# A change to a kernel

A Trainium2 kernel in Tile. Each change is traced through the code before it is run; then its result is given, and at the end why.

## The inputs

From the reference program:

~~~python
D_MODEL = 1024
BATCH = 1
SEQ = 256
DEPTH = 2
GRID_W = 64
CTX_LEN = 256
CHUNK = 64
GLA_HEADS = 4
GLA_DK = 64
GLA_DV = 128
GLA_GATE_RANK = 16
GLA_GATE_TAU = 16.0
ATT_Q_HEADS = 8
ATT_KV_HEADS = 2
ATT_HEAD_DIM = 64
ATT_GROUP = ATT_Q_HEADS // ATT_KV_HEADS
ROPE_AXIS_DIM = ATT_HEAD_DIM // 2
ROPE_THETA = 10000.0
Q_BLOCK = 128
HGRN_HEADS = 8
HGRN_DF = 128
HGRN_DV = D_MODEL // HGRN_HEADS
D_FF = ((8 * D_MODEL + 3 * 256 - 1) // (3 * 256)) * 256
EVEN_SIZES = (GLA_HEADS * GLA_DK, GLA_HEADS * GLA_DK, GLA_HEADS * GLA_DV, GLA_HEADS * GLA_DV, 2 * GLA_GATE_RANK,
              ATT_Q_HEADS * ATT_HEAD_DIM, ATT_KV_HEADS * ATT_HEAD_DIM, ATT_KV_HEADS * ATT_HEAD_DIM)
ODD_SIZES = (HGRN_HEADS * HGRN_DF,) * 3 + (HGRN_HEADS * HGRN_DV,) * 2
EVEN_MIX = GLA_HEADS * GLA_DV + ATT_Q_HEADS * ATT_HEAD_DIM
ODD_MIX = HGRN_HEADS * HGRN_DV
N_HEADS = 16
N_KV_HEADS = 4
HEAD_DIM = D_MODEL // N_HEADS
GROUP = N_HEADS // N_KV_HEADS
ROT_DIM = HEAD_DIM // 4
TOP_K = 2
def setup_inputs(seed=0):
    out = dict(first_inputs(seed))
    for name, value in second_inputs(seed + 1).items():
        if name != "x":
            out[name + "_2"] = value
    return out
def setup_inputs(seed=0):
    import zlib
    import numpy as np
    out = dict(_drawn_inputs(seed))
    spreads = {}
    factors = {'gla_b_gate': 4.051,
     'gla_out_norm': 10.73,
     'att_q_norm': 8.0,
     'att_k_norm': 8.0,
     'hgrn_lower_bounds': 7.287,
     'hgrn_out_norm': 14.629,
     'sinks_2': 8.0,
     'norm_post_mix': 3.277,
     'norm_pre_ffn': 2.768,
     'norm_post_ffn': 3.286}
    for name, (base, spread) in spreads.items():
        noise = np.random.default_rng([zlib.crc32(name.encode()), seed]).standard_normal(out[name].shape)
        drawn = base * np.exp(spread * noise) if base else spread * noise
        out[name] = jnp.asarray(drawn.astype(out[name].dtype))
    for name, factor in factors.items():
        out[name] = (out[name] * factor).astype(out[name].dtype)
    return out
~~~

## The kernel

This version passes the check below. Parts that the changes do not touch are left out, as marked.

~~~python
# ... lines 1 to 6 stand in the diff
from concourse import bass_utils, mybir
F32 = mybir.dt.float32
F32R = mybir.dt.float32r
BF16 = mybir.dt.bfloat16
I32 = mybir.dt.int32
AF = mybir.ActivationFunctionType
ALU = mybir.AluOpType
AX = mybir.AxisListType
PSUM = bass.MemoryType.PSUM
P = 128
D = 1024
KC = D // P
T = 256
FF = 2816
# ... lines 21 to 28 left out
MORE = 3
# ... lines 30 to 61 left out
def weave(*gens):
    live = list(gens)
    while live:
        for g in list(live):
            try:
                next(g)
            except StopIteration:
                live.remove(g)
class Weights:
# ... lines 71 to 78 left out
    def extend(self, pool, n):
        self.more, self.base = pool, self.ring
        self.ring += n
# ... lines 82 to 85 left out
    def add(self, key, src, pieces=None, raw=False, shape=None):
        _, kc, n = shape or src.shape
# ... lines 88 to 90 left out
        self.specs.append((key, src, kc, n))
# ... lines 92 to 94 left out
    def by_rows(self, key, src, shape=None):
        _, kc, n = shape or src.shape
        st = max(1, self.piece // n)
        if shape is None and kc * n > UNIT:
            m = UNIT // n
            for a in range(0, kc, m):
                self.by_rows(key, src[:, a:min(a + m, kc), :])
            return
        self.add(key, src, [(a, min(a + st, kc), 0, n) for a in range(0, kc, st)], shape=shape)
    def by_cols(self, key, src):
        _, kc, n = src.shape
        st = max(128, self.piece // kc // 128 * 128)
        m = UNIT // kc
        for c in range(0, n, m):
            w = min(m, n - c)
            self.add(key, src[:, :, c:c + w], [(0, kc, a, min(a + st, w)) for a in range(0, w, st)])
    def by_cols2(self, key, src, key2, src2):
        m = UNIT // src.shape[1]
        for c in range(0, src.shape[2], m):
            a = len(self.pieces)
            w = min(m, src.shape[2] - c)
            self.by_cols(key, src[:, :, c:c + w])
# ... lines 117 to 124 left out
    def _load(self, upto):
        nc = self.k.nc
        while self.loaded < len(self.specs) and self.loaded <= upto and self.loaded - self.done < self.ring:
            key, src, kc, n = self.specs[self.loaded]
# ... lines 129 to 168 left out
    def next(self, key, n=None):
        i = self.at
        while key[0] != "mod" and self.specs[self.pieces[i][0]][0][0] == "mod":
            self.k.mod_tile(*self.specs[self.pieces[i][0]][0][1:])
            i = self.at
        if i:
            s, _, raw = self.pieces[i - 1]
# ... lines 176 to 179 left out
        assert self.specs[s][0] == key, (self.specs[s][0], key)
# ... lines 181 to 183 left out
    def count(self, kn):
        i = self.at
        while kn > 0:
            k0, k1, _, _ = self.pieces[i][1]
# ... lines 188 to 190 left out
    def take(self, key, m):
        return [self.next(key, self.look + 1 - j) for j in range(m)]
class Kern:
    def __init__(self, tc, I, out, dbg=None):
        self.tc, self.nc, self.I, self.out, self.dbg = tc, tc.nc, I, out, dbg or {}
# ... lines 196 to 210 left out
    def rsqrt(self, x, n, scale, eps, pool):
# ... lines 212 to 222 left out
        for _ in range(3):
# ... lines 224 to 230 left out
    def lin_nat(self, *a, **k):
        for _ in self.g_nat(*a, **k):
            pass
    def g_nat(self, xs, tiles, key, nb, evac, tail=0):
# ... lines 235 to 243 left out
        for b in range(nb):
            ps = None
            k = 0
            while k < kn:
                if tail and b == nb - 1 and self.W.count(kn - k) <= tail:
                    break
                p = self.W.next(key)
                n = p[1][3] - p[1][2]
                ps = ps or [self.ps() for _ in tiles]
                for j, t in enumerate(tiles):
                    k2 = mms(j, t, p, k)
                k = k2
                yield
            if k < kn:
                held = self.W.take(key, self.W.count(kn - k))
                n = held[0][1][3] - held[0][1][2]
                ps = ps or [self.ps() for _ in tiles]
            for j, t in enumerate(tiles):
                if k < kn:
# ... lines 263 to 265 left out
                    if j == len(tiles) - 1:
                        self.W.prime()
                evac(b, j, ps[j][:, :n], n)
                yield
    def lin_T(self, *a, **k):
        for _ in self.g_T(*a, **k):
            pass
    def g_T(self, xs, t0, n, key, nb, evac, halves=False):
        hi, lo = xs
        cb = 0
        while cb < nb:
            (wh, wl), (k0, k1, n0, n1) = self.W.next(key)
            for c in range(0, n1 - n0, P):
# ... lines 279 to 282 left out
                    for kk in range(k1):
                        self.mm3(ps[:m, a:a + st], (wh[:, kk, c:c + m], wl[:, kk, c:c + m]),
                                 (hi[:, kk, t0 + a:t0 + a + st], lo[:, kk, t0 + a:t0 + a + st]), kk == 0, kk == k1 - 1)
                evac(cb, ps[:m, :n])
                cb += 1
                yield
    def rows3(self, ap, c0, n, r0=0, kc=KC):
        return ap[r0:r0 + kc * P, c0:c0 + n].rearrange("(k p) n -> p k n", p=P)
    def cut(self, n, st=512):
        return [(a, min(st, n - a)) for a in range(0, n, st)]
    def plan_mod(self, l, b0, b1):
        for b in range(b0, b1):
            for r in range(0, KC, 4):
                self.W.add(("mod", l, b), self.rows3(self.I["mod_w"][l], 512 * b, 512, r * P, 4), raw=True)
# ... lines 297 to 310 stand in the diff
                    for g in range(2)]
        return src
    def setup(self, const, tmp):
        nc, I = self.nc, self.I
        base = const.tile([P, NBASE], F32, name="base")
        nc.scalar.dma_start(base, I["k_base"])
        self.ident = base[:, IDENT:IDENT + P]
        self.lvl = [base[:, LVL + P * a:LVL + P * (a + 1)] for a in range(7)]
        self.sel = base[:, SEL:SEL + 2]
        va = tmp.tile([P, P], F32, name="va")
        vb = tmp.tile([P, P], F32, name="vb")
        vc = tmp.tile([P, P], F32, name="vc")
        nc.scalar.dma_start(vb[96:98, :], I["gla_b_gate"][0, 0].rearrange("(a b) -> a b", b=P))
        nc.scalar.dma_start(vb[98:100, :], I["gla_b_gate"][0, 1].rearrange("(a b) -> a b", b=P))
# ... lines 325 to 327 left out
        names = ("norm_pre_mix", "norm_pre_ffn", "norm_post_mix", "norm_post_ffn",
                 "ln_mix_g_2", "ln_mix_b_2", "ln_ffn_g_2", "ln_ffn_b_2")
        for a, n in enumerate(names):
            nc.gpsimd.dma_start(va[16 * a:16 * a + 16, :], I[n].rearrange("l (a b) -> (l a) b", b=P))
        nc.gpsimd.dma_start(vc[0:32, :], I["hgrn_lower_bounds"].rearrange("d l (a b) -> (d l a) b", b=P))
        cols = const.tile([P, 3, P], F32, name="cols")
        for a, (v, r) in enumerate(((vb, 116), (va, 128), (vc, 32))):
# ... lines 335 to 339 left out
        self.col = {n: cols[:, 1, 16 * a:16 * a + 16].rearrange("p (l a) -> p l a", l=2) for a, n in enumerate(names)}
        self.c_lb = cols[:, 2, 0:32].rearrange("p (d l a) -> p d l a", d=2, l=2)
        eps = const.tile([P, 2], F32, name="eps")
# ... lines 343 to 345 left out
        sT = const.tile([P, 8, 32], F32, name="sT")
# ... lines 347 to 349 left out
        self.mcol = [const.tile([P, 48, 2], F32, name=f"mcol{l}") for l in range(2)]
    def mod_tile(self, l, b):
        nc = self.nc
        ps = self.ps("t")
        for r in range(2):
            (w, _), _ = self.W.next(("mod", l, b))
            for q in range(4):
                nc.tensor.matmul(ps[32 * q:32 * q + 32, :], self.sT[:, 4 * r + q, :], w[:, q, :], start=r == 0, stop=r == 1)
        rt = self.rows.tile([P, 512], F32, tag="modrow", name="rt")
        nc.scalar.copy(rt, ps)
        p2 = self.ps("t")
        for c in range(4):
            nc.tensor.matmul(p2[:, 2 * c:2 * c + 2], rt[:, c * P:(c + 1) * P], self.sel, start=True, stop=True)
        nc.vector.tensor_tensor(self.mcol[l][:, 4 * b:4 * b + 4, :], p2[:, 0:8].rearrange("p (a r) -> p a r", r=2),
                                self.c_modb[:, l, 4 * b:4 * b + 4].unsqueeze(2).to_broadcast([P, 4, 2]), op=ALU.add)
    def scale_col(self, l, vec, gain, pool, name, one):
        t = pool.tile([P, 8, 2], F32, name=name)
        g = self.col[gain][:, l, :].unsqueeze(2).to_broadcast([P, 8, 2])
        m = self.mcol[l][:, vec * 8:vec * 8 + 8, :]
        self.nc.vector.scalar_tensor_tensor(t, m, 1.0 if one else 0.0, g, op0=ALU.add, op1=ALU.mult)
        return t
    def bcast_row(self, dst, cols):
        nc = self.nc
        for h in range(2):
            ps = self.ps("t")
            for c in range(4):
                nc.tensor.matmul(ps[:, c * P:(c + 1) * P], cols[:, 4 * h + c:4 * h + c + 1].to_broadcast([P, P]),
                                 self.ident, start=True, stop=True)
            nc.scalar.copy(dst[:, h * 512:(h + 1) * 512], ps)
    def to_hT(self, xn, hT, t0, nch):
        nc = self.nc
        for c2 in range(0, nch, 2):
            ps = self.ps("t")
            for c in range(2):
                for t in range(2):
                    nc.tensor.transpose(ps[:, (2 * c + t) * P:(2 * c + t + 1) * P],
                                        xn[:, t, (c2 + c) * P:(c2 + c + 1) * P], self.ident)
# ... lines 387 to 393 left out
    def rsqrt1(self, x, scale, e, tag):
# ... lines 395 to 402 left out
        for _ in range(3):
# ... lines 404 to 406 left out
    def rms_T(self, x, xn, hT, t0, A, B):
        nc, w = self.nc, self.work
        ss = w.tile([P, 1], F32, tag="ss", name="ss", bufs=4)
        nc.scalar.activation(xn, x, AF.Square, accum_out=ss)
        y = self.rsqrt1(ss, 1.0 / D, 1e-6, "n")
        nc.vector.tensor_scalar(xn[:, :512], x[:, :512], y, None, op0=ALU.mult)
        nc.scalar.activation(xn[:, 512:], x[:, 512:], AF.Copy, scale=y)
        self.tile_T(xn, hT, t0, A, B)
    def tile_T(self, xn, hT, t0, A, B):
        nc = self.nc
        for g in range(2):
            ps = self.ps("t")
            for c in range(4):
                nc.tensor.transpose(ps[:, c * P:(c + 1) * P], xn[:, (4 * g + c) * P:(4 * g + c + 1) * P], self.ident)
# ... lines 421 to 427 left out
    def post_half(self, pool, o, src, g, h, early):
# ... lines 429 to 435 left out
        if h == 0:
            e = w.tile([P, 1], F32, tag="phe", name="phe", bufs=4)
            nc.vector.tensor_scalar(e, ss, 1.0 / D, 1e-6, op0=ALU.mult, op1=ALU.add)
            early.append(e)
    def post_end(self, x, o, early):
        y = self.rsqrt1(early[2], 1.0 / D, early[1], "p")
# ... lines 442 to 444 left out
    def ffn(self, key, hT, ntok, parts, pool, ev, tail=0, halves=0):
        nc = self.nc
        nt = ntok // P
        mx = max(nf for _, nf in parts)
        for pi, (f0, nf) in enumerate(parts):
            hi = pool.tile([P, mx, ntok], F32R, tag="ffhi", name="ffhi")
            lo = pool.tile([P, mx, ntok], F32R, tag="fflo", name="fflo")
            for f in range(nf):
# ... lines 453 to 460 left out
                self.lin_T(hT, 0, ntok, key + "g", 1, ev_g, hv)
                self.lin_T(hT, 0, ntok, key + "u", 1, ev_u, hv)
            self.lin_nat((hi[:, :nf, :], lo[:, :nf, :]), list(range(nt)), key + "d", 2,
                         lambda b, j, ps, n: ev(pi, b, j, ps), tail if pi == len(parts) - 1 else 0)
# ... lines 465 to 490 left out
    def recur(self, pool, G, hpp, K, Q, f, q0, Sd, So):
# ... lines 492 to 497 left out
        while h <= P:
# ... lines 499 to 501 left out
            ps = [self.ps(self.rtag) for _ in range(hpp)]
# ... lines 503 to 533 left out
            yield
# ... lines 535 to 538 left out
    def diag_scores(self, G, hpp, NB, Sd, terms, scale):
        nc = self.nc
        ps = [self.ps(self.rtag) for _ in range(hpp)]
        for g in range(G):
            for b in range(NB):
                for e in range(hpp):
                    tt = terms(e, g, b)
                    for i, (a, r) in enumerate(tt):
# ... lines 547 to 571 left out
    def readout(self, G, hpp, s, Sd, So, Q, q0, st, v, h0, gsil, gt0):
# ... lines 573 to 575 left out
        ps = [self.ps(self.rtag) for _ in range(hpp)]
        b0 = (s * T - q0) // P
        for g in range(G):
            for it in range(2):
                for e in range(hpp):
# ... lines 581 to 583 left out
                    qi = (b0 + it) * P
# ... lines 585 to 588 left out
                    for jt in range(2):
                        nc.tensor.matmul(out, (Sd if jt == it else So)[:, e, g, b0 + jt, :], v[:, 2 * s + jt, c:c + P],
                                         start=jt == 0 and st is None, stop=jt == 1)
        ss = self.work.tile([P, 2 * NH], F32, tag="ssh", name="ssh")
        junk = self.work.tile([P, D], BF16, tag="junk", name="junk", bufs=1)
# ... lines 594 to 618 left out
        nc.scalar.activation(p[:, :n], ps, AF.Exp, bias=nb, scale=scale, accum_out=sm)
        if sink is not None:
            se = w.tile([P, 1], F32, tag="se", name="se", bufs=4)
            nc.scalar.activation(se, sink, AF.Exp, bias=nb)
            nc.vector.tensor_tensor(sm, sm, se, op=ALU.add)
        ri = w.tile([P, 1], F32, tag="ri", name="ri", bufs=4)
        nc.vector.reciprocal(ri, sm)
        nc.vector.tensor_scalar(p[:, :n], p[:, :n], ri, None, op0=ALU.mult)
        pt = self.ps("t")
        for c in range(n // P):
            nc.tensor.transpose(pt[:, c * P:(c + 1) * P], p[:, c * P:(c + 1) * P], self.ident)
        nc.scalar.copy(PT[:, :n // P, slot, :], pt[:, :n].rearrange("p (c t) -> p c t", t=P))
    def plan_even(self):
# ... lines 632 to 640 stand in the diff
            self.W.by_rows("eo", self.rows3(w, c0, 512, 0, 4))
            self.W.by_rows("eo", self.pair_rows(w, c0, 512, 512), shape=(P, 4, 512))
    def bload(self, pool, ap, n, name, eng=None):
        t = pool.tile([P, n], F32, name=name)
        (eng or self.nc.gpsimd).dma_start(t, bass.AP(tensor=ap.tensor, offset=ap.offset, ap=[[0, P], [1, n]]))
        return t
    def even_mixer(self, hT, mixT_of, xp, B2, B3):
        nc, I, tc = self.nc, self.I, self.tc
        v = nc.vector
        with ExitStack() as st:
            keep = st.enter_context(tc.tile_pool(name="ekeep", bufs=1))
            gon = self.bload(keep, I["gla_out_norm"], P, "gon")
            gqk = keep.tile([P, 640], F32, name="gqk")
# ... lines 654 to 657 left out
            rope = keep.tile([P, 2, 64], F32, name="rope")
            nc.gpsimd.dma_start(rope, I["k_rope"].rearrange("(t p) n -> p t n", p=P))
            vv = B2[:, :2048].rearrange("p (a b) -> p a b", a=4)
            gs = B2[:, 2048:].rearrange("p (a b) -> p a b", a=4)
            fg = B3[:, :2048].rearrange("p (a d b) -> p a d b", a=2, d=2)
            qr = B3[:, 2048:3072].rearrange("p (a b) -> p a b", a=2)
            kr = B3[:, 3072:].rearrange("p (a b) -> p a b", a=2)
            with tc.tile_pool(name="gtmp", bufs=2) as gt:
# ... lines 666 to 671 left out
                def ev_qk(c, ps):
                    if c < 2:
                        nc.scalar.activation(qr[:, c, :], ps, AF.Copy, scale=0.125)
                    else:
                        nc.scalar.copy(kr[:, c - 2, :], ps)
                self.lin_T(hT, 0, 512, "eqk", 4, ev_qk)
                for c in range(4):
# ... lines 679 to 689 left out
                    nc.scalar.activation(fg[:, pr, 1 - d, :], m, AF.Exp, scale=1.0 / 16.0)
            att = st.enter_context(tc.tile_pool(name="att", bufs=1))
            gp = st.enter_context(tc.tile_pool(name="gla", bufs=1))
            qk = att.tile([P, 4, 640], F32, tag="qk", name="qk")
            av = att.tile([P, 4, P], F32, name="av")
            self.lin_nat(hT, range(4), "eaq", 1, lambda b, j, ps, n: self.pair_copy(qk[:, j, :512], ps))
            def ev_kv(b, j, ps, n):
                nc.scalar.copy(qk[:, j, 512:640], ps[:, :P])
                nc.scalar.copy(av[:, j, :], ps[:, P:])
            self.lin_nat(hT, range(4), "ekv", 1, ev_kv)
            g_att = self.even_att(att, qk, av, gqk, rope, mixT_of)
            next(g_att)
            self.lin_nat(hT, range(4), "ev", 1, lambda b, j, ps, n: nc.scalar.copy(vv[:, j, :], ps))
            def ev_og(b, j, ps, n):
                nc.scalar.activation(gs[:, j, :], ps, AF.Silu)
                g = gs[:, j, :].rearrange("p (a b) -> p a b", b=P)
# ... lines 706 to 712 stand in the diff
        for pr in range(2):
            qk = xp.tile([P, 2, 1, 2, 512], F32, tag="xl", name="glaQK")
            Q, K = qk[:, 0], qk[:, 1]
            f = fg[:, pr:pr + 1]
            q1, k1 = qr[:, pr, :], kr[:, pr, :]
            v.tensor_tensor(Q[:, 0], f[:, 0], q1.unsqueeze(1).to_broadcast([P, 2, 512]), op=ALU.mult)
            nc.scalar.copy(K[:, 0], k1.unsqueeze(1).to_broadcast([P, 2, 512]))
            S = xp.tile([P, 2, 2, 1, 4, P], F32, tag="xc", name="glaS")
            Sd, So = S[:, 0], S[:, 1]
            self.diag_scores(1, 2, 4, Sd, lambda e, g, b: [(k1[e * 64:e * 64 + 64, b * P:(b + 1) * P],
                                                            q1[e * 64:e * 64 + 64, b * P:(b + 1) * P])], 2.0)
            yield
            yield from self.recur(gp, 1, 2, K, Q, f, 0, Sd, So)
            sta = self.ctx_state(gp, 1, 2, K, vv, 2 * pr)
            yield
            for s in range(2):
                self.readout(1, 2, s, Sd, So, Q, 0, sta if s else None, vv, 2 * pr, gs, 2 * s)
                c = 2 * pr
                self.to_hT(gs[:, 2 * s:2 * s + 2, c * P:(c + 2) * P], (mixT[0][:, c:c + 2], mixT[1][:, c:c + 2]), s * T, 2)
                yield
    def pair_copy(self, dst, ps):
        self.nc.scalar.copy(dst.rearrange("p (j g d) -> p g j d", g=2, d=64), ps.rearrange("p (g j d) -> p g j d", g=2, d=64))
    def even_att(self, att, qk, av, gqk, rope, mixT_of):
# ... lines 736 to 738 left out
        for t in range(4):
# ... lines 740 to 747 left out
            xp = qk[:, t, :]
            if t >= 2:
                xx = xp.rearrange("p (h i r) -> p h i r", r=2, i=32)
# ... lines 751 to 761 left out
            for j in range(4):
                nc.tensor.transpose(ps[:, j * P:(j + 1) * P], xp[:, j * P:(j + 1) * P], self.ident)
            nc.scalar.copy(qT[:, :, t * P:(t + 1) * P], ps.rearrange("p (j t) -> p j t", t=P))
            ps = self.ps("t")
            nc.tensor.transpose(ps[:, :P], xp[:, 512:640], self.ident)
            v.tensor_copy(kT[:, t * P:(t + 1) * P], ps[:, :P])
        yield
        mixT = mixT_of()
        yield mixT
        for t in range(4):
# ... lines 772 to 774 left out
            for j in range(4):
# ... lines 776 to 780 left out
                yield
# ... lines 782 to 786 left out
            hi = mixT[0][:, 4:8, t * P:(t + 1) * P]
            nc.scalar.copy(hi, pv)
            v.tensor_tensor(mixT[1][:, 4:8, t * P:(t + 1) * P], pv, hi, op=ALU.subtract)
            yield
    def plan_odd(self):
        w = self.I["odd_w_in"][0]
        for b in range(2):
            self.W.by_rows("oi", self.rows3(w, 3072 + 512 * b, 512))
        for b in range(2):
            self.W.by_rows("og", self.rows3(w, 4096 + 512 * b, 512))
        for b in range(4):
            for k, a in (("oq", 0), ("of", 1024), ("ob", 2048)):
                self.W.by_cols(k, self.rows3(w, a + 256 * b, 256))
    def odd_mixer(self, hT, mixT_of, B0, B1, out):
        nc, I, tc = self.nc, self.I, self.tc
        v = nc.vector
        with ExitStack() as st:
            keep = st.enter_context(tc.tile_pool(name="okeep", bufs=1))
            hon = self.bload(keep, I["hgrn_out_norm"], P, "hon")
            lb = keep.tile([P, 2, 2, 8], F32, name="lb")
# ... lines 807 to 810 left out
            vv = B0.rearrange("p (a b) -> p a b", a=4)
            gs = B1[:, :2048].rearrange("p (a b) -> p a b", a=2)
            K = B1[:, 2048:].rearrange("p (g d t) -> p g d t", g=2, d=2)
            self.lin_nat(hT, range(4), "oi", 2, lambda b, j, ps, n: nc.scalar.copy(vv[:, j, b * 512:(b + 1) * 512], ps))
            def ev_og(b, j, ps, n):
                g = gs[:, j, b * 512:(b + 1) * 512]
# ... lines 817 to 820 left out
            def project(r):
                q = keep.tile([P, 2, T], F32, tag="fq", name="fq", bufs=2)
                f = keep.tile([P, 2, 2, 512], F32, tag="ff", name="ff", bufs=2)
                r += [q, f]
                yield from self.g_T(hT, T, T, "oq", 2, lambda c, ps: nc.scalar.activation(q[:, c, :], ps, AF.Silu))
                for d, k in ((0, "of"), (1, "ob")):
                    yield from self.g_T(hT, 0, 512, k, 2, lambda c, ps: nc.scalar.activation(f[:, c, 1 - d, :], ps, AF.Tanh, scale=0.5))
            def recurrence(h0, q, f):
                Q = keep.tile([P, 2, 2, T], F32, tag="oQ", name="oQ")
                for g in range(2):
                    for d in range(2):
                        v.tensor_scalar(f[:, g, 1 - d, :], f[:, g, 1 - d, :], lb[:, 1, d, h0 + g:h0 + g + 1],
                                        lb[:, 0, d, h0 + g:h0 + g + 1], op0=ALU.mult, op1=ALU.add)
                        v.tensor_scalar(K[:, g, d, :], f[:, g, 1 - d, :], -1.0, 1.0, op0=ALU.mult, op1=ALU.add)
                    v.tensor_tensor(Q[:, g], f[:, g, :, T:], q[:, g, :].unsqueeze(1).to_broadcast([P, 2, T]), op=ALU.mult)
                Sd = keep.tile([P, 1, 2, 2, P], F32, tag="oSd", name="oSd")
                So = keep.tile([P, 1, 2, 2, P], F32, tag="oSo", name="oSo")
                self.diag_scores(2, 1, 2, Sd, lambda e, g, b: [(K[:, g, d, T + b * P:T + (b + 1) * P],
                                                                q[:, g, b * P:(b + 1) * P]) for d in range(2)], 1.0)
                yield
                yield from self.recur(keep, 2, 1, K, Q, f, T, Sd, So)
                sta = self.ctx_state(keep, 2, 1, K, vv, h0)
                yield
                self.readout(2, 1, 1, Sd, So, Q, T, sta, vv, h0, gs, 0)
            self.rtag = "sc"
# ... lines 846 to 859 stand in the diff
    def run(self, start="", stop=""):
        nc, tc, I = self.nc, self.tc, self.I
        with ExitStack() as es:
            const = es.enter_context(tc.tile_pool(name="const", bufs=1))
            self.work = es.enter_context(tc.tile_pool(name="work", bufs=2))
            wp = es.enter_context(tc.tile_pool(name="wring", bufs=RING, side="right"))
            sp = es.enter_context(tc.tile_pool(name="wsplit", bufs=SPLIT, side="right"))
            xp = es.enter_context(tc.tile_pool(name="xres", bufs=1))
            self.pp = {t: es.enter_context(tc.tile_pool(name="ps" + t, bufs=b, space=PSUM))
                       for t, b in (("mm", 4), ("t", 2), ("sc", 2))}
            self.W = W = Weights(self, RING, SPLIT - 1, wp, sp)
            f0 = [(0, 8), (8, 7), (15, 7)]
            f1 = [(0, 22)]
# ... lines 873 to 880 stand in the diff
            self.plan_second(0)
            self.plan_second(1)
            self.plan_moe()
            self.plan_ple(1)
            W.prefetch()
            with tc.tile_pool(name="stmp", bufs=1) as tmp:
                self.setup(const, tmp)
            def load_x():
                xc, xl = (xp.tile([P, 2, D], F32, tag=n, name=n) for n in ("xc", "xl"))
                nc.scalar.dma_start(xc, I["ctx"][0].rearrange("(t p) d -> p t d", p=P))
                nc.scalar.dma_start(xl, I["x"][0].rearrange("(t p) d -> p t d", p=P))
                return [xc[:, 0], xc[:, 1], xl[:, 0], xl[:, 1]]
            first = es.enter_context(ExitStack())
            hp = first.enter_context(tc.tile_pool(name="hp", bufs=1))
# ... lines 895 to 899 left out
            def rms4(j, x, xn, hT, A, l, vec):
                self.rms_T(x[j], xn[:, j, :], hT, j * P, A[:, :, seg[j]], self.mcol[l][:, 8 * vec:8 * vec + 8, seg[j]])
            x = load_x()
            with tc.tile_pool(name="rows", bufs=1) as self.rows:
                for b in range(4):
                    self.mod_tile(0, b)
                A1 = self.scale_col(0, 1, "norm_pre_mix", const, "A1_0", True)
                hT = new_hT(0)
                xn = big(2).rearrange("p (a b) -> p a b", a=4)
                for j in range(4):
                    rms4(j, x, xn, hT, A1, 0, 0)
                mixT = self.even_mixer(hT, lambda: new_hT(0), xp, big(2), big(3))
            if "mixT" in self.dbg:
                self.dump("mixT", mixT[0].bitcast(F32)); self.dump("mixTl", mixT[1].bitcast(F32))
# ... lines 914 to 916 left out
            g2 = self.scale_col(0, 2, "norm_post_mix", const, "g2_0", False)
            g5 = self.scale_col(0, 5, "norm_post_ffn", const, "g5_0", False)
            A2 = self.scale_col(0, 4, "norm_pre_ffn", const, "A2_0", True)
            with tc.tile_pool(name="l0g", bufs=1) as gp:
                with tc.tile_pool(name="l0o", bufs=1) as op:
                    og = op.tile([P, 4, D], F32, name="og")
                    xn = og
                    G = [op.tile([P, D], F32, name=f"G{r}") for r in range(2)]
                    for r in range(2):
                        self.bcast_row(G[r], g2[:, :, r])
                    hT = new_hT(2)
                    early = [[] for _ in range(4)]
                    def ev_o(b, j, ps, n):
                        self.post_half(op, og[:, j, :], ps, G[seg[j]], b, early[j])
                        if b == 1:
                            self.post_end(x[j], og[:, j, :], early[j])
                            rms4(j, x, xn, hT, A2, 0, 3)
                    self.lin_nat(mixT, range(4), "eo", 2, ev_o, SPLIT)
# ... lines 935 to 937 left out
                G5 = [gp.tile([P, D], F32, name=f"G5{r}") for r in range(2)]
                for r in range(2):
                    self.bcast_row(G5[r], g5[:, :, r])
                with tc.tile_pool(name="ffn0", bufs=1) as fp, tc.tile_pool(name="rows", bufs=1) as self.rows:
                    o4 = big(0).rearrange("p (a b) -> p a b", a=4)
                    early = [[] for _ in range(4)]
                    nxt = []
                    def ev0(pi, b, j, ps):
# ... lines 946 to 952 left out
                        if not nxt:
                            nxt.append(self.scale_col(1, 1, "norm_pre_mix", const, "A1_1", True))
                            nxt.append(big(1).rearrange("p (a b) -> p a b", a=4))
                            nxt.append(new_hT(2))
                        self.post_half(fp, o4[:, j, :], o, G5[seg[j]], b, early[j])
                        if b == 1:
                            self.post_end(x[j], o4[:, j, :], early[j])
                            rms4(j, x, nxt[1], nxt[2], nxt[0], 1, 0)
                    self.ffn("f0", hT, 512, f0, fp, ev0, SPLIT, 2)
                    hT = nxt[2]
            for j, n in ((0, "x_ctx0"), (2, "x_lat0")):
                for t in range(2):
                    self.dump(n, x[j + t], lambda d: d[:, t, :])
# ... lines 966 to 974 stand in the diff
                early = [[] for _ in range(2)]
                def ev_o(b, j, ps, n):
                    if not post:
# ... lines 978 to 987 stand in the diff
                        self.rms_T(x[j], xn[:, j, :], hT, j * P, A2[:, :, 0], self.mcol[1][:, 24:32, 0])
                return self.g_nat(mixT, range(2), "oo", 2, ev_o, SPLIT)
            g_out = self.odd_mixer(hT, lambda: new_hT(2, T), big(0), big(1), out1)
            for _ in g_out:
                pass
            hq, hT = post[0], post[3]
            for t in range(2):
                self.dump("xmix_lat1", x[t], lambda d: d[:, t, :])
# ... lines 996 to 1002 stand in the diff
                    if not nxt:
                        nxt.append(self.pair_q(hq, 2))
                    self.post_half(fp, o2[:, j, :], ps, G, b, early[j])
                    if b == 1:
                        self.post_end(x[j], o2[:, j, :], early[j])
                        for g in range(2):
                            self.half_T(x[j], g, nxt[0], j * P)
                self.ffn("f1", hT, T, f1, fp, ev1, SPLIT)
            for t in range(2):
                self.dump("x_lat1", x[t], lambda d: d[:, t, :])
            if stop == "l1":
                return
            self.second(es, x, nxt[0], hq, xp, stop)
    @staticmethod
    def pair_q(hq, i):
        return tuple(hq.tile([P, 8, T], F32R, tag=f"q{i + j}", name=f"q{j}") for j in range(2))
    def plan_second(self, i):
        I, W = self.I, self.W
        for b in range(3):
            W.by_rows(f"qkv{i}", self.rows3(I["w_qkv_2"][i], 512 * b, 512))
        for c0 in (0, 512):
            for r0 in (0, 512):
                W.by_rows(f"wo{i}", self.pair_rows(I["w_o_2"][i], c0, 512, r0), shape=(P, 4, 512))
        if i == 0:
            self.plan_ffn("f2", I["w_ffn_gate_2"][0], I["w_ffn_up_2"][0], I["w_ffn_down_2"][0], [(0, 14), (14, 14)])
            self.plan_ple(i)
    def plan_ple(self, i):
        I, W = self.I, self.W
        for h in range(2):
            W.by_rows(f"pp{i}", self.rows3(I["w_ple_proj_2"][i], 512 * h, 512, kc=2))
        for h in range(2):
            W.by_rows(f"pg{i}", self.rows3(I["w_ple_gate_2"][i], 512 * h, 512))
    def rope2_tables(self, pool):
        nc, v = self.nc, self.nc.vector
        I = self.I
# ... lines 1038 to 1053 left out
        for j, (turn, add) in enumerate(((0.25, np.pi / 2), (0.0, 0.0))):
# ... lines 1055 to 1064 left out
    def attn2(self, i, hT, cs, mixT, neg, sinks):
        nc, v, tc = self.nc, self.nc.vector, self.tc
        with tc.tile_pool(name=f"att2{i}", bufs=1) as ap:
            qkv = ap.tile([P, 2, 1536], F32, name="qkv")
            def ev(b, j, ps, n):
# ... lines 1070 to 1073 left out
            self.lin_nat(hT, range(2), f"qkv{i}", 3, ev)
# ... lines 1075 to 1096 left out
            for t in range(2):
                n = P * (t + 1)
                for G in range(2):
                    po = self.ps("mm")
                    PT = [ap.tile([P, 2, 4, P], F32, tag="PT2", name="PT2", bufs=4) for _ in range(2)]
# ... lines 1102 to 1117 left out
                    hi = mixT[0][:, 4 * G:4 * G + 4, t * P:(t + 1) * P]
                    nc.scalar.copy(hi, pv)
                    v.tensor_tensor(mixT[1][:, 4 * G:4 * G + 4, t * P:(t + 1) * P], pv, hi, op=ALU.subtract)
# ... lines 1121 to 1124 left out
    def ln_end(self, x, xn, acc, hT, t0, rows, cols):
# ... lines 1126 to 1131 left out
        v.tensor_scalar(xn[:, :512], x[:, :512], mv[:, 0:1], y, op0=ALU.subtract, op1=ALU.mult)
        nc.scalar.activation(xn[:, 512:], x[:, 512:], AF.Identity, scale=y, bias=nm)
        self.tile_T(xn, hT, t0, *cols)
        for h in range(2):
            sl = slice(h * 512, (h + 1) * 512)
            nc.gpsimd.tensor_tensor(x[:, sl], xn[:, sl], rows[0][:, sl], op=ALU.mult)
            nc.gpsimd.tensor_tensor(x[:, sl], x[:, sl], rows[1][:, sl], op=ALU.add)
    def ln_params(self, pool, what, i):
        I = self.I
        gn, bn = f"ln_{what}_g_2", f"ln_{what}_b_2"
        return ((self.bload(pool, I[gn][i], D, "lng", self.nc.scalar), self.bload(pool, I[bn][i], D, "lnb", self.nc.scalar)),
                (self.col[gn][:, i, :], self.col[bn][:, i, :]))
    def ple_proj(self, i, pool, xp):
# ... lines 1145 to 1149 left out
        pl = xp.tile([P, 2, D], F32, tag="xc", name="pl")
# ... lines 1151 to 1153 left out
    def ple(self, i, x, pl, hT, pool, done):
        nc, v = self.nc, self.nc.vector
        def ev(b, j, ps, n):
# ... lines 1157 to 1162 left out
        self.lin_nat(hT, range(2), f"pg{i}", 2, ev, SPLIT)
    def second(self, es, x, hT, hq, xp, stop):
        nc, v, tc, I = self.nc, self.nc.vector, self.tc, self.I
        c2 = es.enter_context(tc.tile_pool(name="c2", bufs=1))
        neg = c2.tile([P, 2 * P], BF16, name="neg")
        with tc.tile_pool(name="neg32", bufs=1) as tmp:
# ... lines 1169 to 1182 left out
        for i in range(2):
            a = 2 if i == 0 else 0
            mixT = self.pair_q(hq, 2 - a)
            self.attn2(i, hT, cs, mixT, neg, sinks if i else None)
            with tc.tile_pool(name=f"s2{i}", bufs=1) as sp:
                rows, cols = self.ln_params(sp, "mix", i)
                xn = sp.tile([P, 2, D], F32, name="xn")
                hT = self.pair_q(hq, a)
                acc = [[], []]
                def ev_o(b, j, ps, n):
                    resid(True, b, j, ps)
                    self.ln_half(x[j], b, acc[j])
                    if b:
                        self.ln_end(x[j], xn[:, j, :], acc[j], hT, j * P, rows, cols)
                self.lin_nat(mixT, range(2), f"wo{i}", 2, ev_o, SPLIT)
# ... lines 1198 to 1200 left out
            with ExitStack() as st:
                sp = st.enter_context(tc.tile_pool(name=f"s3{i}", bufs=1))
                rows, cols = self.ln_params(sp, "ffn", i)
                acc2 = [[], []]
                if i == 0:
                    h2 = []
                    xn = sp.tile([P, 2, D], F32, name="xn")
                    def ev_f(pi, b, j, ps):
                        if not h2:
                            h2.append(self.pair_q(hq, 2 - a))
                        resid(pi == 0, b, j, ps)
                        if pi == 1:
                            self.ln_half(x[j], b, acc2[j])
                            if b:
                                self.ln_end(x[j], xn[:, j, :], acc2[j], h2[0], j * P, rows, cols)
                    with tc.tile_pool(name="ffn2", bufs=1) as fp:
                        self.ffn("f2", hT, T, [(0, 14), (14, 14)], fp, ev_f, SPLIT)
                    pl = self.ple_proj(i, sp, xp)
                    h2 = h2[0]
                else:
                    self.moe(x, hT, self.pair_q(hq, 2 - a))
# ... lines 1222 to 1224 left out
                    sp = st.enter_context(tc.tile_pool(name="tail", bufs=1))
                    xn = sp.tile([P, 2, D], F32, name="xn")
                    h2 = self.pair_q(hq, 2 - a)
                    pl = self.ple_proj(i, sp, xp)
                    for j in range(2):
                        for h in range(2):
                            self.ln_half(x[j], h, acc2[j])
                        self.ln_end(x[j], xn[:, j, :], acc2[j], h2, j * P, rows, cols)
                dumps(f"z{i}")
                hT = self.pair_q(hq, a)
# ... lines 1235 to 1244 left out
            if i == 0:
                self.W.extend(es.enter_context(tc.tile_pool(name="wmore", bufs=MORE)), MORE)
    def plan_moe(self):
        I, W = self.I, self.W
        g, u, d = I["w_exp_gate_2"][0], I["w_exp_up_2"][0], I["w_exp_down_2"][0]
        for e in range(NEXP):
            for b in range(8):
                if b < 7:
                    W.by_rows("xg", self.rows3(g[e], 512 * b, 512))
                    W.by_rows("xu", self.rows3(u[e], 512 * b, 512))
                if b:
                    W.by_rows("xd", self.rows3(d[e], 0, D, 512 * (b - 1), 4))
    def route(self, x, hT, pool):
        nc, v, I = self.nc, self.nc.vector, self.I
# ... lines 1259 to 1309 left out
    def moe(self, x, hT, xs):
        tc = self.tc
        with ExitStack() as es:
# ... lines 1313 to 1319 left out
            with tc.tile_pool(name="moe", bufs=1) as mp:
# ... lines 1321 to 1362 left out
    def expert(self, mp, e, xe, gate, OT, x):
        nc, v = self.nc, self.nc.vector
        W = self.W
        y = [self.ps("sc") for _ in range(2)]
        def down(b, hT):
            k = 0
            while k < 4:
                (wh, wl), (k0, k1, _, _) = W.next("xd")
# ... lines 1371 to 1377 left out
        for b in range(7):
            gu = []
            for key in ("xg", "xu"):
                ps = self.ps("mm")
                k = 0
                while k < KC:
                    (wh, wl), (k0, k1, _, _) = W.next(key)
# ... lines 1385 to 1409 left out
    def overflow(self, x, hT, late, mi):
        nc, v, tc, I = self.nc, self.nc.vector, self.tc, self.I
        wg, wu, wd = (I[n][0] for n in ("w_exp_gate_2", "w_exp_up_2", "w_exp_down_2"))
        most = nc.values_load(mi[0:1, 0:1], min_val=0, max_val=2 * P)
        with tc.If(most > P):
            with tc.tile_pool(name="ovf", bufs=1) as op:
                xT = op.tile([P, KC, T], F32, name="oxT")
                v.tensor_tensor(xT, hT[0].bitcast(F32), hT[1].bitcast(F32), op=ALU.add)
                cur = op.tile([P, 1], F32, name="cur")
                v.memset(cur, 0.0)
                with tc.For_i(0, NEXP) as e:
                    mk = op.tile([P, NEXP], F32, name="mk")
                    v.tensor_scalar(mk, self.iota8, cur, None, op0=ALU.is_equal)
# ... lines 1423 to 1426 left out
                    for b in range(7):
                        gu = []
                        for w in (wg, wu):
                            wt = op.tile([P, KC, 512], F32, tag="owt", name="owt", bufs=2)
                            nc.sync.dma_start(wt, w[bass.ds(e, 1)].rearrange("o (k p) n -> p (o k) n", p=P)[:, :, b * 512:(b + 1) * 512])
                            pp = [self.ps("mm") for _ in range(2)]
# ... lines 1433 to 1436 left out
                        wt = op.tile([P, 4, D], F32, tag="owt", name="owt", bufs=2)
                        nc.sync.dma_start(wt, wd[bass.ds(e, 1)].rearrange("o (k p) n -> p (o k) n", p=P)[:, 4 * b:4 * b + 4, :])
# ... lines 1439 to 1453 left out
                    v.tensor_scalar(cur, cur, 1.0, None, op0=ALU.add)
_INS = ["x", "c", "ctx", "c_ctx", "mod_w", "mod_b", "norm_pre_mix", "norm_post_mix", "norm_pre_ffn", "norm_post_ffn",
        "even_w_in", "gla_w_gate", "gla_b_gate", "gla_out_norm", "att_q_norm", "att_k_norm", "even_w_out",
        "odd_w_in", "hgrn_lower_bounds", "hgrn_out_norm", "odd_w_out", "ffn_w_gate", "ffn_w_up", "ffn_w_down",
# ... lines 1458 to 1460 left out
def kernel(**inputs):
# ... lines 1462 to 1466 left out
    out = nc.dram_tensor("out_0_dram", (1, T, D), F32, kind="ExternalOutput").ap()
# ... lines 1468 to 1471 left out
~~~

## The check

Each version is built for the chip and then run in the instruction-level simulator with its race detector on. The run must end, and the outputs must be finite and agree with the reference within bounds. A version can fail by a data race, a semaphore race, a deadlock, NaN or inf, wrong values, a read of memory that it has not written, or a refusal by the build. The simulator fills memory that was never written with NaN and refuses most reads of bytes that still belong to an earlier tile. Tile gives a tile its slot at its first write; tiles of one tag take their slots in the order in which the code first writes them, while other ready work may be reordered; a deadlock over slots is found when the kernel is built.

## Change 1, to the kernel above

~~~diff
--- before.py
+++ after.py
@@ -1,6 +1,6 @@
 import numpy as np
 from contextlib import ExitStack
-from itertools import islice
+from itertools import chain, islice
 import concourse.bass as bass
 import concourse.bacc as bacc
 import concourse.tile as tile
@@ -297,14 +297,13 @@
     def plan_ffn(self, key, wg, wu, wd, parts, mods=0):
         m = 0
         for f0, nf in parts:
-            for a, n in self.cut(nf * P):
+            for a, n in self.cut(nf * P, 256):
                 self.W.by_cols2(key + "g", self.rows3(wg, f0 * P + a, n), key + "u", self.rows3(wu, f0 * P + a, n))
                 if m < mods:
-                    self.plan_mod(1, m, m + 2)
-                    m += 2
+                    self.plan_mod(1, m, m + 1)
+                    m += 1
             for c0 in (0, 512):
-                for a, n in self.cut(nf, 8):
-                    self.W.by_rows(key + "d", self.rows3(wd, c0, 512, (f0 + a) * P, n))
+                self.W.by_rows(key + "d", self.rows3(wd, c0, 512, f0 * P, nf))
     def pair_rows(self, w, c0, n, r0):
         def src(v):
             return [(v[g * 64:(g + 1) * 64], w[r0 + 256 * g:r0 + 256 * g + 256, c0:c0 + n].rearrange("(k p) n -> p k n", p=64))
@@ -632,9 +631,13 @@
         w = self.I["even_w_in"][0]
         self.W.by_cols("ez", self.rows3(w, 1536, 32))
         self.W.by_cols("eqk", self.rows3(w, 0, 512))
-        for i, (k, a, n) in enumerate((("eaq", 1568, 512), ("ekv", 2080, 256), ("ev", 512, 512), ("eog", 1024, 512))):
-            self.plan_mod(0, 4 + 2 * i, 6 + 2 * i)
+        for k, a, n in (("eaq", 1568, 512), ("ekv", 2080, 256), ("ev", 512, 512), ("eog", 1024, 512)):
             self.W.by_rows(k, self.rows3(w, a, n))
+        self.plan_mod(0, 4, 12)
+    def mods(self, l, b0, b1):
+        for b in range(b0, b1):
+            self.mod_tile(l, b)
+            yield
     def plan_even_out(self):
         w = self.I["even_w_out"][0]
         for c0 in (0, 512):
@@ -706,7 +709,7 @@
                 v.tensor_tensor(g, g, gon.unsqueeze(1).to_broadcast([P, 4, P]), op=ALU.mult)
             self.lin_nat(hT, range(4), "eog", 1, ev_og)
             mixT = next(g_att)
-            weave(g_att, self.even_gla(gp, xp, qr, kr, fg, vv, gs, mixT))
+            weave(g_att, self.even_gla(gp, xp, qr, kr, fg, vv, gs, mixT), self.mods(0, 4, 12))
         return mixT
     def even_gla(self, gp, xp, qr, kr, fg, vv, gs, mixT):
         nc, v = self.nc, self.nc.vector
@@ -846,14 +849,15 @@
             nxt = []
             for _ in project(nxt):
                 pass
+            self.rows = keep
             for i in range(3):
                 cur, nxt = nxt, []
-                weave(recurrence(2 * i, *cur), project(nxt))
+                weave(recurrence(2 * i, *cur), chain(project(nxt), self.mods(1, 4, 8 if i == 2 else 4)))
             mixT = mixT_of()
             for i in range(3):
                 self.to_hT(gs[:, :, i * 256:(i + 1) * 256], [m[:, 2 * i:2 * i + 2] for m in mixT], 0, 2)
             g_out = out(mixT)
-            weave(recurrence(6, *nxt), islice(g_out, 3))
+            weave(recurrence(6, *nxt), chain(self.mods(1, 8, 12), islice(g_out, 3)))
             self.to_hT(gs[:, :, 768:1024], [m[:, 6:8] for m in mixT], 0, 2)
             self.rtag = "mm"
         return g_out
@@ -873,8 +877,9 @@
             self.plan_mod(0, 0, 4)
             self.plan_even()
             self.plan_even_out()
-            self.plan_ffn("f0", I["ffn_w_gate"][0], I["ffn_w_up"][0], I["ffn_w_down"][0], f0, 12)
+            self.plan_ffn("f0", I["ffn_w_gate"][0], I["ffn_w_up"][0], I["ffn_w_down"][0], f0, 4)
             self.plan_odd()
+            self.plan_mod(1, 4, 12)
             for c0 in (0, 512):
                 W.by_rows("oo", self.rows3(I["odd_w_out"][0], c0, 512))
             self.plan_ffn("f1", I["ffn_w_gate"][1], I["ffn_w_up"][1], I["ffn_w_down"][1], f1)
@@ -966,9 +971,6 @@
             if stop == "l0":
                 return
             x = x[2:]
-            g2 = self.scale_col(1, 2, "norm_post_mix", const, "g2_1", False)
-            g5 = self.scale_col(1, 5, "norm_post_ffn", const, "g5_1", False)
-            A2 = self.scale_col(1, 4, "norm_pre_ffn", const, "A2_1", True)
             o2 = xp.tile([P, 2, D], F32, tag="xc", name="o2")
             post = []
             def out1(mixT):
@@ -978,10 +980,11 @@
                         post.append(es.enter_context(tc.tile_pool(name="hq", bufs=1, side="right")))
                         post.append(first.enter_context(tc.tile_pool(name="l1", bufs=1)))
                         G = post[1].tile([P, D], F32, name="G")
-                        self.bcast_row(G, g2[:, :, 0])
+                        self.bcast_row(G, self.scale_col(1, 2, "norm_post_mix", const, "g2_1", False)[:, :, 0])
                         hq = post[0]
-                        post.extend((G, self.pair_q(hq, 0), post[1].tile([P, 2, D], F32, name="xn")))
-                    _, l1, G, hT, xn = post
+                        post.extend((G, self.pair_q(hq, 0), post[1].tile([P, 2, D], F32, name="xn"),
+                                     self.scale_col(1, 4, "norm_pre_ffn", const, "A2_1", True)))
+                    _, l1, G, hT, xn, A2 = post
                     self.post_half(l1, o2[:, j, :], ps, G, b, early[j])
                     if b == 1:
                         self.post_end(x[j], o2[:, j, :], early[j])
@@ -996,7 +999,7 @@
             first.close()
             with tc.tile_pool(name="ffn1", bufs=1) as fp:
                 G = fp.tile([P, D], F32, name="G")
-                self.bcast_row(G, g5[:, :, 0])
+                self.bcast_row(G, self.scale_col(1, 5, "norm_post_ffn", const, "g5_1", False)[:, :, 0])
                 early = [[] for _ in range(2)]
                 nxt = []
                 def ev1(pi, b, j, ps):
~~~

### Trace

1. The diff in order.
- Import: `chain` joins `islice`.
- `plan_ffn`: column cut 512 becomes 256, one layer-1 mod block is planned per cut instead of two, and the `wd` call drops `self.cut(nf, 8)`.
- `plan_even`: layer-0 blocks 4..11 move from between the projections to after "eog". The generator `mods` is new; it calls `mod_tile` (PSUM tag "t", SBUF tag "modrow", `mcol`).
- `even_mixer`: `self.mods(0, 4, 12)` joins the weave.
- `odd_mixer`: `self.rows = keep`; `mods(1, 4, 8)` runs after the third woven projection, `mods(1, 8, 12)` before `islice(g_out, 3)`.
- `run`: 4 mod blocks in f0, 8 planned after `plan_odd`; `g2_1`, `A2_1`, `g5_1` are computed later, and `post` gains a sixth element.

2. Does splitting `wd` inside `by_rows` keep the units? `by_rows` with `shape is None` and `kc * n > UNIT` recurses in steps of `m = UNIT // n`. UNIT is not printed. For UNIT 2048, m = 4: 22 rows give 4,4,4,4,4,2; the old 8,8,6 split into the same list. For UNIT 4096, m = 8 gives 8,8,6, again the old list. For 8 and 7 rows: 4,4 and 4,3, or 8 and 7. Each recursive call passes at most UNIT and so reaches `add`. Row order is unchanged, so `g_nat` meets the same k sequence.

3. Does the 256 cut keep f0's gate/up order? Part 0 is 1024 columns: 256 four times. Parts of 7 blocks: 256, 256, 256, 128. `ffn` takes one P-wide piece per `lin_T(..., 1, ...)`, so pieces must be 128 wide, as in the passing code. `by_cols2` with `w = min(m, ...)` handles 256 and 128. For f1, 2816 = 11 x 256, and for f2, 1792 = 7 x 256. Each g unit is still followed by its u unit; the interleaving lines are left out, but 256- and 128-wide units stay multiples of 128.

4. Which layer-1 blocks exist when layer 0 ends? In part 0, m runs 0, 1, 2, 3, so blocks 0..3 are planned inside f0 part 0. `W.next("f0g")`, or `next("f0d")` after the fourth, meets a "mod" piece and calls `mod_tile` itself, with the `rows` pool of the ffn0 scope open. `ev0` reads vec 1 (columns 8..15, blocks 2, 3) and vec 0 (blocks 0, 1). Both are written before any f0 down evacuation.

5. Can `count` take a mod piece for a data piece? It is called only at `b == nb - 1` with a tail. Before "eo" block 1, the mods stand ahead of block 0 and are already consumed. Likewise "oo", and f0's last part contains no mods. No mod lies in a counted range.

6. Layer-0 consumption. After `lin_nat(..., "eog", ...)` the next pieces are mod (0,4), r = 0 and 1. Neither `even_gla` nor the printed `even_att` calls `W.next`, so `mods` alone advances the stream: first trip b = 4, middle b = 8, last b = 11, and `assert self.specs[s][0] == key` holds each time. `weave` returns only when every generator is exhausted, so blocks 4..11 exist before `g2` (vec 2, blocks 4, 5), `A2` (vec 4, blocks 8, 9), vec 3 (6, 7) and `g5` (10, 11). `even_mixer` runs inside the `rows` scope.

7. Could `mod_tile` starve the two "t" slots in the weave? It writes `ps`, copies to `rt`, then writes `p2`; `ps` has its last reader before `p2` is written. Thus one free slot suffices. `to_hT` and the softmax transposes take "t" and evacuate within one step. Lines 772 to 786 of `even_att` are partly hidden; even one "t" tile held over a yield would leave a slot. Two TensorE writers share a bank only inside one tile, as in `ps`: four matmuls to quadrants 0, 32, 64, 96, with `start` at r = 0 in each. The Trainium skill's PSUM page makes the cleared region one bank by the written quadrants, so each quadrant's group stands alone.

8. Odd stream order: oi, og, then (oq, of, ob) four times, then mods (1,4..11), then "oo". `project` runs once before the loop and at i = 0, 1, 2, which is four. `chain` starts `mods` only after `project` is exhausted. At i = 0 and 1 the range is 4..4, empty. At i = 2 blocks 4, 5, 6, 7 run. In the last weave blocks 8..11 run, then `g_out` takes 3 steps. `recurrence` calls no `W.next`. Keys match in every trip.

9. Is `self.rows` a live pool then? The ffn0 `rows` pool has closed, but `self.rows = keep` precedes the loop, and the first `project` has no mod ahead of its pieces. `keep` closes when `odd_mixer` returns; all mods are consumed by then and f1 plans none. No later `mod_tile` can reach the closed pool.

10. Does the first "oo" evacuation come too early for its columns? `islice(g_out, 3)` runs after block 11, so even an evacuation inside it would find `mcol[1]` complete. `scale_col(1, 2)` reads blocks 4, 5; `scale_col(1, 4)` 8, 9; vec 3 (24:32) 6, 7; `scale_col(1, 5)` 10, 11. Tile orders these vector writes before the reads.

11. Names: `post` holds hq, l1, G, the pair, xn, A2: six items, unpacked as six. `post[3]` is still the pair. `A2` is local to `ev_o`; the removed `g2`, `g5` have no other layer-1 reader printed. `[:, :, 0]` of the [P, 8, 2] tile is the same [P, 8] as before. `const` already received "A1_1" under deeply nested pools.

12. Space: `okeep` grows by [P, 512] F32 = 2 KiB. Its printed tiles are fq 4, ff 16, oQ 4, oSd 2, oSo 2 KiB plus small ones; `recur`'s are hidden, so no total can be formed. The ffn0 scope already carried 32 KiB of hi/lo, 8 KiB of G5 and 2 KiB of rows over the same base pools, which speaks for room without proving it.

13. Ring: 16 mod specs now stand in a row where 8 stood at most (`plan_mod(0, 0, 4)`). Each `next` retires its predecessor, and the matmuls of r = 0 are emitted before the second `next`. The split look-ahead lines are hidden; a long raw run already opens the stream.

14. Weighing: nothing printed breaks. The riskiest new access is the "modrow" tile in `keep`, closed by `self.rows = keep` and by block 11 preceding the return. The remaining doubts are the 2 KiB in `okeep` and the hidden look-ahead over a 16-piece raw run. The forecast is that the version will pass.

Verdict before the run: it passes the check (chance of passing: 82 in 100).

### Result

The version passed the check.

## Why change 1 passed

A near version read memory that it had not written, or went out of bounds:

~~~text
RuntimeError: Attempt to read data for sbuf tensor mcol1_126 (id: 18) accessed memory that's uninitialized
~~~

From that version to this one:

~~~diff
--- before.py
+++ after.py
@@ -972,7 +972,4 @@
                 return
             x = x[2:]
-            g2 = self.scale_col(1, 2, "norm_post_mix", const, "g2_1", False)
-            g5 = self.scale_col(1, 5, "norm_post_ffn", const, "g5_1", False)
-            A2 = self.scale_col(1, 4, "norm_pre_ffn", const, "A2_1", True)
             o2 = xp.tile([P, 2, D], F32, tag="xc", name="o2")
             post = []
@@ -984,8 +981,9 @@
                         post.append(first.enter_context(tc.tile_pool(name="l1", bufs=1)))
                         G = post[1].tile([P, D], F32, name="G")
-                        self.bcast_row(G, g2[:, :, 0])
+                        self.bcast_row(G, self.scale_col(1, 2, "norm_post_mix", const, "g2_1", False)[:, :, 0])
                         hq = post[0]
-                        post.extend((G, self.pair_q(hq, 0), post[1].tile([P, 2, D], F32, name="xn")))
-                    _, l1, G, hT, xn = post
+                        post.extend((G, self.pair_q(hq, 0), post[1].tile([P, 2, D], F32, name="xn"),
+                                     self.scale_col(1, 4, "norm_pre_ffn", const, "A2_1", True)))
+                    _, l1, G, hT, xn, A2 = post
                     self.post_half(l1, o2[:, j, :], ps, G, b, early[j])
                     if b == 1:
@@ -1002,5 +1000,5 @@
             with tc.tile_pool(name="ffn1", bufs=1) as fp:
                 G = fp.tile([P, D], F32, name="G")
-                self.bcast_row(G, g5[:, :, 0])
+                self.bcast_row(G, self.scale_col(1, 5, "norm_post_ffn", const, "g5_1", False)[:, :, 0])
                 early = [[] for _ in range(2)]
                 nxt = []
~~~

The change could most easily have broken where layer 1's modulation columns are read. Blocks 4..11 of `mcol[1]` are now produced only inside `odd_mixer`, by `self.mods(1, 4, 8 if i == 2 else 4)` and `self.mods(1, 8, 12)`. The old lines computing `g2`, `g5` and `A2` stood right after `x = x[2:]`, before `odd_mixer` is called. In the near version they still stood there and read vec 2, 5 and 4, which are columns 16:24, 40:48 and 32:40, or blocks 4, 5, 10, 11, 8, 9. None had been written, so the simulator reported that a read of `mcol1_126` "accessed memory that's uninitialized". The message names the tensor, not the instruction; the first reader in code order is likely the `g2_1` call.

This version makes those calls inside `ev_o` and after `first.close()`. `chain(self.mods(1, 8, 12), islice(g_out, 3))` exhausts the mods before the first step of `g_out`, so all twelve blocks precede each read. Vec 3, read as `self.mcol[1][:, 24:32, 0]`, is in blocks 6, 7 and equally safe.

The deciding rule comes from code and message: Tile orders a read after writes traced before it, and cannot supply a write traced later. In the earlier kernel, `plan_ffn` with 12 mods finished these blocks during the first FFN.

On a chip. No chip run of this version is shown, and a pass in the simulator leaves that open.

The trace in hindsight. Step 10 decided it: it lists blocks 4, 5, 8, 9, 6, 7, 10 and 11 and puts each read after block 11. Step 11 follows the removed names, though neither step says outright that the old place of those calls would read unwritten columns.

Step 13's "where 8 stood at most (`plan_mod(0, 0, 4)`)" is true. In the unchanged plan, `plan_even` put two blocks, four specs, before "eaq", and the first run was 8; the figure holds there. With two specs per block, eight blocks give 16, so that count is right too.

Steps 2, 3, 7, 12 and 13 rested on left-out lines: UNIT, the interleaving, `even_att`'s banks, the `okeep` total and look-ahead. The pass settles these.

To carry over. When a producer's work is moved later in the traced program, list every reader of its buffer by column range and check that each read is traced after the last block that writes its columns, including helper values computed early.
